# A change to a kernel

A Trainium2 kernel in raw Bass. Each change is traced through the code before it is run; then its result is given, and at the end why.

## The inputs

From the reference program:

~~~python
D_MODEL = 1024
BATCH = 1
SEQ = 256
DEPTH = 2
D_CONV_A = 512
CONV_A_WIDTH = 3
D_CONV_B = 512
CONV_B_WIDTH = 31
N_HEADS = 16
HEAD_DIM = 64
D_ATTN = N_HEADS * HEAD_DIM
BLOCK_Q = 128
N_GROUPS = 4
EXPERTS_PER_GROUP = 8
N_EXPERTS = N_GROUPS * EXPERTS_PER_GROUP
TOP_K = 2
D_EXPERT = 512
ROW_CHUNK = 256
LN_EPS = 1e-5
DEEPNORM_ALPHA = (2 * DEPTH) ** 0.25
DEEPNORM_BETA = (8 * DEPTH) ** -0.25
N_EVEN = (DEPTH + 1) // 2
N_ODD = DEPTH // 2
D_IN_EVEN = 3 * D_CONV_A + 2 * D_CONV_B
D_MIX_EVEN = D_CONV_A + D_CONV_B
N_HEADS_2 = D_MODEL // HEAD_DIM
MOBA_HEADS = N_HEADS_2 // 2
DIL_HEADS = N_HEADS_2 - MOBA_HEADS
MOBA_BLOCK = 256
MOBA_TOPK = 3
MOBA_QCHUNK = 16
DIL_PAIRS = ((128, 1), (512, 4), (2048, 16))
DIL_BLOCK = 128
NSA_HEADS = N_HEADS_2
NSA_GROUPS = 4
NSA_HPG = NSA_HEADS // NSA_GROUPS
NSA_CMP_LEN = 32
NSA_CMP_STRIDE = 16
NSA_CMP_HIDDEN = 2 * HEAD_DIM
NSA_SEL_BLOCK = 64
NSA_SEL_TOPN = 16
NSA_WINDOW = 512
NSA_WIN_BLOCK = 128
NSA_QCHUNK = 32
def setup_inputs(seed=0):
    out = dict(first_inputs(seed))
    for name, value in second_inputs(seed + 1).items():
        if name != "x":
            out[name + "_2"] = value
    return out
def setup_inputs(seed=0):
    import zlib
    import numpy as np
    out = dict(_drawn_inputs(seed))
    spreads = {}
    factors = {'even_conv_b_bias': 4.733,
     'even_norm_b_b': 8.0,
     'router_group_b': 8.0,
     'router_expert_b': 7.54,
     'norm_mix_2': 8.0,
     'norm_ffn_2': 5.122,
     'norm_ple_2': 200.0,
     'qn_moba_2': 8.0,
     'kn_moba_2': 8.0,
     'qn_dil_2': 8.0,
     'kn_dil_2': 8.0,
     'qn_nsa_2': 8.0,
     'kn_cmp_2': 88.179,
     'kn_slc_2': 8.0,
     'kn_win_2': 8.0,
     'cmp_k_pos_2': 8.0,
     'cmp_k_b1_2': 64.0,
     'cmp_k_b2_2': 170.788,
     'cmp_v_pos_2': 23.47,
     'cmp_v_b1_2': 200.0,
     'cmp_v_b2_2': 64.0}
    for name, (base, spread) in spreads.items():
        noise = np.random.default_rng([zlib.crc32(name.encode()), seed]).standard_normal(out[name].shape)
        drawn = base * np.exp(spread * noise) if base else spread * noise
        out[name] = jnp.asarray(drawn.astype(out[name].dtype))
    for name, factor in factors.items():
        out[name] = (out[name] * factor).astype(out[name].dtype)
    return out
~~~

## The kernel

This version passes the check below. Parts that the changes do not touch are left out, as marked.

~~~python
from contextlib import ExitStack
import numpy as np
import concourse.bass as bass
from concourse import mybir
F32 = mybir.dt.float32
I32 = mybir.dt.int32
U32 = mybir.dt.uint32
F32R = mybir.dt.float32r
ALU = mybir.AluOpType
ACT = mybir.ActivationFunctionType
AX = mybir.AxisListType
P = 128
S = 256
D = 1024
DC = D // P
NT = S // P
DEPTH = 2
NE = 32
NG = 4
F_E = 512
# ... lines 21 to 25 left out
ALPHA = (2 * DEPTH) ** 0.25
# ... lines 27 to 30 left out
WIN = 32
W2 = 2 * WIN
NOV = S * 2 // WIN - 1
SLOTS = 2 * S
YR = NE * WIN
# ... lines 36 to 40 left out
def host_constants():
    p = np.arange(P)[:, None]
    j = np.arange(P)[None, :]
    parts = [
        ("ident", p == j),
        ("ones", np.ones((P, P))),
# ... lines 47 to 52 stand in the diff
        ("io32m", np.broadcast_to(np.arange(NE) - 64, (P, NE))),
        ("io32", np.broadcast_to(np.arange(NE), (P, NE))),
        ("io4m", np.broadcast_to(np.arange(NG) - 64, (P, NG))),
        ("windows", np.broadcast_to(np.arange(NOV), (P, NOV))),
    ]
    at = 0
# ... lines 59 to 61 left out
    return np.concatenate([np.asarray(a, np.float32) for _, a in parts], 1)
# ... lines 63 to 89 left out
class Queue:
    def __init__(self, sem):
        self.sem, self.n, self.items, self.seen = sem, 0, [], {}
    def wait(self, *toks):
        for t in toks:
            if t is None:
                continue
            if isinstance(t, list):
                self.wait(*t)
                continue
            sem, v = t
            if self.seen.get(sem.name, 0) < v:
                self.seen[sem.name] = v
                self.items.append(("wait", sem, v))
    def op(self, fn, *toks):
        self.wait(*toks)
        self.n += 1
        self.items.append(("inc", fn, self.sem, 1))
        return self.sem, self.n
    def quiet(self, fn, *toks):
        self.wait(*toks)
        self.items.append(("plain", fn))
    def dma(self, fn, counter, *toks):
        self.wait(*toks)
        self.items.append(("inc", fn, counter.sem, 16))
        return counter.next(16)
    def last(self):
        return (self.sem, self.n) if self.n else None
# ... lines 118 to 122 left out
    def bump(self, fn, counter, *toks):
        self.wait(*toks)
        self.items.append(("inc", fn, counter.sem, 1))
# ... lines 126 to 137 left out
class Counter:
    def __init__(self, sem):
        self.sem, self.n = sem, 0
    def next(self, by):
        self.n += by
        return self.sem, self.n
def kernel_body(nc, I, out):
    ctx = ExitStack()
    with ctx:
        def sb(name, shape, dt=F32):
            return ctx.enter_context(nc.sbuf_tensor(name, shape, dt))
        def sem(name):
            return ctx.enter_context(nc.semaphore(name))
# ... lines 151 to 164 stand in the diff
        small = sb("small", [P, 1100])
        oi = sb("oi", [1, 64], I32)
        yi = sb("yi", [P, 2 * NT], U32)
        ps = [ctx.enter_context(nc.psum_tensor(f"ps{i}", [P, 512], F32)) for i in range(8)]
        ys = nc.dram_tensor("ys", [YR + SLOTS + WIN, D], F32, kind="Internal").ap()
        tv = nc.dram_tensor("tv", [2, NH, 384], F32, kind="Internal").ap()
        PE, DV, AC, PL = (Queue(sem(n)) for n in ("s_pe", "s_dve", "s_act", "s_pool"))
        SP = Queue(sem("s_sp"))
        c_in = Counter(sem("s_in"))
        c_ring = [Counter(sem(f"s_ring{i}")) for i in range(NRING)]
        c_gb = Counter(sem("s_gb"))
        c_rw = Counter(sem("s_rw"))
        c_y = [Counter(sem(f"s_y{i}")) for i in range(2)]
        c_yg = [Counter(sem(f"s_yg{i}")) for i in range(NT)]
        c_tv = Counter(sem("s_tv"))
        c_bias = [Counter(sem(f"s_bias{i}")) for i in range(3)]
        c_sm = Counter(sem("s_sm"))
        c_out = Counter(sem("s_out"))
        c_ov = [{n: Counter(sem(f"s_ov_{n}{l}")) for n in ("dma", "pe", "act", "dve", "pool", "y")} for l in range(DEPTH)]
        def C(name, rows=P):
            a, b = CONST_COLS[name]
            return cst[0:rows, a:b]
        ident, ones = C("ident"), C("ones")
# ... lines 188 to 193 left out
        class Area:
            def __init__(self):
                self.at = self.at_r = 0
            def take(self, *shape):
                v = arena[:, self.at:self.at + int(np.prod(shape))]
                self.at += int(np.prod(shape))
                assert self.at <= AW, self.at
                return shaped(v, shape)
            def take_r(self, *shape):
                v = arena_r[:, self.at_r:self.at_r + int(np.prod(shape))]
                self.at_r += int(np.prod(shape))
                assert self.at_r <= ARW, self.at_r
                return shaped(v, shape)
        sm_at = [0]
        def S_(*shape):
            n = int(np.prod(shape))
            v = small[:, sm_at[0]:sm_at[0] + n]
            sm_at[0] += n
            assert sm_at[0] <= 1100
            return shaped(v, shape)
# ... lines 214 to 221 left out
        free = [None] * 8
# ... lines 223 to 320 left out
        def transposed(src, toks):
            done = []
            for tt in range(NT):
                for h in range(2):
                    b = 2 * tt + h
                    bank = ps[b]
# ... lines 327 to 334 left out
                    oh, ol = (v[:, 4 * h:4 * h + 4, tt * P:tt * P + P] for v in (XH, XL))
# ... lines 336 to 340 left out
        def part(src, hi, lo, toks):
            t = AC.op(lambda e: e.activation(hi, src, ACT.Copy), toks)
            return DV.op(lambda e: e.tensor_tensor(lo, src, hi.bitcast(F32), ALU.subtract), t)
        def by_tokens(lhs, n_chunks, banks, toks, chunks, c0=0):
            for c in range(c0, c0 + n_chunks):
# ... lines 346 to 348 left out
                for tt in range(NT):
                    for l, w, first, last in ((lh, wl, True, False), (lh, wh, False, False), (ll, wh, False, True)):
                        for h in range(2):
# ... lines 352 to 354 left out
                            fn = lambda e, b=b, l=l[:, tt * P:tt * P + P], w=w[:, h * 512:h * 512 + 512], a=c == 0 and first, z=c == chunks - 1 and last: e.matmul(
                                ps[b][:, :], l, w, start=a, stop=z)
                            if last and ((tt == 1 and h == 1) or c == chunks - 1):
                                t = done[b] = PE.op(fn)
                            else:
# ... lines 360 to 365 stand in the diff
                PE.wait(tok, toks)
                wh, wl = (v.rearrange("p (c n) -> p c n", c=4) for v in (wh, wl))
                for i in range(n_out):
                    PE.wait(free[banks[i]])
                    o, cs_ = ps[banks[i]][:, 0:S], slice(i * P, i * P + P)
                    for c in range(4):
                        x = 4 * hf + c
                        PE.quiet(lambda e, o=o, cs_=cs_, c=c, x=x, wl=wl: e.matmul(o, wl[:, c, cs_], XH[:, x, :], start=(x == 0), stop=False))
                        PE.quiet(lambda e, o=o, cs_=cs_, c=c, x=x, wh=wh: e.matmul(o, wh[:, c, cs_], XL[:, x, :], start=False, stop=False))
                        fn = lambda e, o=o, cs_=cs_, c=c, x=x, wh=wh: e.matmul(o, wh[:, c, cs_], XH[:, x, :], start=False, stop=(x == 7))
                        if c == 3:
                            t = PE.op(fn)
                        else:
                            PE.quiet(fn)
                        if x == 7:
                            done[banks[i]] = t
                piece_free[k] = t
            return [done[b] for b in banks]
# ... lines 384 to 417 left out
        gb_free, gb_n = [None], [0]
# ... lines 419 to 435 left out
        def normalise(tt, ks, res, gb):
            km, k = ks[tt]
            k0 = DV.op(lambda e: e.scalar_tensor_tensor(R[:, tt, :], R[:, tt, :], nag[:, tt, 0:1], GB[:, 0, :], ALU.subtract, ALU.mult), km, gb)
            k = DV.op(lambda e: e.reciprocal(nrs[:, tt:tt + 1], nrs[:, tt:tt + 1]), k)
            res.append(DV.op(lambda e: e.scalar_tensor_tensor(X[:, tt, :], R[:, tt, :], nrs[:, tt:tt + 1], GB[:, 1, :], ALU.mult, ALU.add), k0, k))
        def rms_to(toks, g, after=None):
# ... lines 442 to 444 left out
            ks = [AC.op(lambda e, tt=tt: e.activation(R[:, tt, :], X[:, tt, :], ACT.Square, accum_out=ss[:, tt:tt + 1]), of_tile(toks, tt), after)
                  for tt in range(NT)]
            for tt in range(NT):
                k = DV.op(lambda e, tt=tt: e.tensor_scalar(nrs[:, tt:tt + 1], ss[:, tt:tt + 1], 1.0 / D, RMS_EPS, ALU.mult, ALU.add), ks[tt])
                k = AC.op(lambda e, tt=tt: e.activation(nrs[:, tt:tt + 1], nrs[:, tt:tt + 1], ACT.Sqrt), k)
                k = DV.op(lambda e, tt=tt: e.reciprocal(nrs[:, tt:tt + 1], nrs[:, tt:tt + 1]), k)
                res.append(DV.op(lambda e, tt=tt: e.scalar_tensor_tensor(R[:, tt, :], X[:, tt, :], nrs[:, tt:tt + 1], GB[:, 0, :], ALU.mult, ALU.mult), k, gb))
# ... lines 452 to 466 stand in the diff
        t = DV.op(lambda e: e.memset(rel[:, :], 1.0))
        AC.dma(lambda e: e.dma_start(rel[0:32, :], I["rel_bias_2"]), c_tab, t)
        k_tab = AC.dma(lambda e: e.dma_start(tables, I["bias_tables"]), c_tab)
        dummy = sb("spare", [P, 2])
# ... lines 471 to 482 stand in the diff
                t = PE.op(lambda e, a=a: e.matmul(ps[a][0:NH, 0:384], rel[:, :], tables[:, 384 * a:384 * a + 384], start=True, stop=True), k_tab, free[a])
                k = DV.op(lambda e, a=a: e.tensor_copy(tvs[:, a, :], ps[a][0:NH, 0:384]), t)
                free[a] = [k]
            PL.dma(lambda e: e.dma_start(tv.rearrange("a h c -> h a c"), tvs), c_tv, k)
            for tt in range(NT):
                for c in range(NCMP):
                    at = 768 + c * S + tt * P
                    t = PE.op(lambda e, tt=tt, c=c, at=at: e.matmul(ps[2][:, (tt * NCMP + c) * NH:(tt * NCMP + c) * NH + NH],
# ... lines 491 to 500 stand in the diff
            ac, ab, gc, sg, sq = A.take(4, S), A.take(4, S), A.take(4, S), A.take(4, S), A.take(4, S)
            ya, yb = sg, sq
            yh, yl = A.take_r(8, S), A.take_r(8, S)
            mean, var = A.take(S), A.take(S)
            z = [DV.op(lambda e: e.memset(gp[:, :, 0:30], 0.0)), DV.op(lambda e: e.memset(ap_[:, :, 0:2], 0.0))]
            kg = []
            for j in range(2):
                tv_ = by_channels(2, (4, 5), kx)
                tg = by_channels(2, (6, 7), kx)
                for h in range(2):
                    i = 2 * j + h
                    t = AC.op(lambda e, i=i, h=h: e.activation(sg[:, i, :], ps[6 + h][:, 0:S], ACT.Sigmoid), tg[h])
                    free[6 + h] = [t]
                    t = DV.op(lambda e, i=i, h=h: e.tensor_tensor(gp[:, i, 30:286], ps[4 + h][:, 0:S], sg[:, i, :], ALU.mult), t, tv_[h])
                    free[4 + h] = [t]
                    kg.append(t)
            def conv_b(i, Q):
                t = Q.op(lambda e: e.tensor_scalar(gc[:, i, :], gp[:, i, 0:S], cw[:, i, 0:1], cw[:, i, 34:35], ALU.mult, ALU.add), kg[i], z)
                yield t
                for k in range(1, 31):
# ... lines 521 to 531 stand in the diff
                t = by_channels(2, (2 * j, 2 * j + 1), kx)
                for h in range(2):
                    i = 2 * j + h
# ... lines 535 to 549 stand in the diff
                    i = 2 * j + h
                    k = AC.op(lambda e, i=i: e.activation(ab[:, i, :], ps[i][:, 0:S], ACT.Copy), t[h])
# ... lines 552 to 558 stand in the diff
                t2 = []
                for i in range(4):
                    if tap == 0:
                        t2.append(DV.op(lambda e, i=i: e.tensor_scalar(ya[:, i, :], ap_[:, i, 0:S], cw[:, i, 31:32], None, ALU.mult), ka[i], z))
                    else:
                        t2.append(DV.op(lambda e, i=i, tap=tap: e.scalar_tensor_tensor(
# ... lines 565 to 568 left out
            def sums(src, toks, bank):
                PE.wait(toks, free[bank])
# ... lines 571 to 589 left out
            ks = part(yb, yh[:, 4:8, :], yl[:, 4:8, :], ks)
            k = by_tokens(lambda c: (yh[:, c, :], yl[:, c, :]), 8, [0, 1, 2, 3], lambda c: ky if c < 4 else ks, 8)
            DV.wait((c_tv.sem, c_tv.n))
            return residual([0, 1, 2, 3], k, ALPHA, R)
# ... lines 594 to 600 stand in the diff
            Pm = A.take_r(NT, SLOTS)
            r_ = lambda at, *shape: shaped(arena_r[:, at:at + int(np.prod(shape))], shape)
            xe = [r_(1024 * i, DC, W2) for i in range(2)]
            hT = [r_(2048 + 512 * i, 4, W2) for i in range(2)]
            usb = [A.take(2 * F_E) for _ in range(2)]
            sil = [A.take(4, WIN) for _ in range(2)]
            hh = [A.take(4, WIN) for _ in range(2)]
            low = [A.take(512) for _ in range(2)]
            ysb = [A.take(D) for _ in range(2)]
# ... lines 610 to 630 stand in the diff
            goh, gt, gi = S_(NT, NG), S_(NT, NG), S_(NT)
            gl = lg[:, :, 0:NG]
            t = V(lambda e: e.tensor_reduce(gm, gl, AX.X, ALU.max), t)
            t = kgd = V(lambda e: e.tensor_tensor(gd, gl, bc(gm.unsqueeze(2), NT, NG), ALU.subtract), t)
            ka = AC.op(lambda e: e.activation(ge, gd, ACT.Exp), t)
            t = V(lambda e: e.tensor_tensor(gt, gl, bc(gm.unsqueeze(2), NT, NG), ALU.is_equal), t)
# ... lines 637 to 645 left out
            oh = [S_(NT, NE) for _ in range(2)]
            mx = [S_(NT) for _ in range(2)]
            ix = [S_(NT) for _ in range(2)]
            eq = S_(NT, NE)
            io = bc(C("io32m").unsqueeze(1), NT, NE)
            for k in range(2):
                t = V(lambda e, k=k: e.tensor_reduce(mx[k], ml, AX.X, ALU.max), t)
                t = V(lambda e, k=k: e.tensor_tensor(eq, ml, bc(mx[k].unsqueeze(2), NT, NE), ALU.is_equal), t)
                t = V(lambda e, k=k: e.tensor_tensor(eq, eq, io, ALU.mult), t)
                t = V(lambda e, k=k: e.tensor_reduce(ix[k], eq, AX.X, ALU.min), t)
                t = V(lambda e, k=k: e.tensor_tensor(oh[k], io, bc(ix[k].unsqueeze(2), NT, NE), ALU.is_equal), t)
                if k == 0:
                    t = V(lambda e: e.scalar_tensor_tensor(ml, oh[0], -BIG, ml, ALU.mult, ALU.add), t)
            M = S_(NT, NE)
# ... lines 660 to 708 stand in the diff
                k_pm.append(V(lambda e, tt=tt: e.scalar_tensor_tensor(Pm[:, tt, :], C("slot"), pk[:, 1, tt:tt + 1], Pm[:, tt, :].bitcast(F32),
                                                                      ALU.is_equal, ALU.add), a))
            k_xs = []
            for c in range(DC):
                b = c % 4
                PE.wait(free[b], k_pm, kxh, kxl)
                for i, (x, tt) in enumerate(((xl, 0), (xl, 1), (xh, 0), (xh, 1))):
                    fn = lambda e, b=b, c=c, x=x, tt=tt, i=i: e.matmul(ps[b][:, :], x[:, tt, c * P:c * P + P], Pm[:, tt, :], start=(i == 0), stop=(i == 3))
                    if i < 3:
                        PE.quiet(fn)
                    else:
                        t = PE.op(fn)
                if c % 2:
                    k = AC.op(lambda e, b=b, c=c: e.activation(XsT[:, c, 0:SLOTS], ps[b][:, :], ACT.Copy), t)
                else:
# ... lines 724 to 762 stand in the diff
            def gather(e_):
                ap = oi[0:1, e_:e_ + 1]
                PL.wait(k_oi, k_xs, kz, up_done.get(e_ - 2))
                hi, lo = xe[e_ % 2][:, :, 0:WIN], xe[e_ % 2][:, :, WIN:W2]
                def fn(e):
                    r = e.value_load(ap, min_val=0, max_val=SLOTS)
# ... lines 769 to 774 left out
            def up(e_, chunks):
                u = U[e_ % 2]
                PE.wait(xe_done[e_])
# ... lines 778 to 796 left out
            def turn(e_):
                i = e_ % 2
                tb = ps[TB][:, 0:8 * WIN].rearrange("p (m c n) -> p m c n", m=2, c=4)
                PE.wait(usb_done[e_], free[TB])
                for m in range(2):
                    for f in range(4):
                        at = m * F_E + f * P
# ... lines 804 to 812 left out
            def down(e_):
                i = e_ % 2
                PE.wait(split_done[e_])
# ... lines 816 to 830 left out
                for h in range(2):
                    k = AC.op(lambda e, h=h: e.activation(low[h][0:WIN, :], ps[YB[h]][WIN:W2, :], ACT.Copy), t, low_free[h])
                    k = low_free[h] = DV.op(lambda e, h=h: e.tensor_tensor(ysb[i][0:WIN, h * 512:h * 512 + 512], low[h][0:WIN, :], ps[YB[h]][0:WIN, :], ALU.add), k, y_done[i])
                    free[YB[h]] = [k]
                    ks.append(k)
# ... lines 836 to 842 stand in the diff
                    gather(e_ + 1)
# ... lines 844 to 855 stand in the diff
            for q in (PE, AC, DV, PL):
                q.wait(k_ofl)
            bp, ba, bv, bg = (q.branch(some) for q in (PE, AC, DV, PL))
            bs = Queue(None)
            xo, so = usb[0][:, 0:DC * WIN].rearrange("p (c n) -> p c n", c=DC), usb[0][:, 512:1024]
            ho, to, yo = usb[1][:, 0:512], usb[1][:, 512:512 + 4 * WIN].rearrange("p (c n) -> p c n", c=4), ysb[0]
            first = [q.last() for q in (PE, AC, DV, PL)] + [t for t in y_done]
            for q in (bp, ba, bv, bg, bs):
                q.wait(first, k_ofl)
# ... lines 865 to 919 left out
        def stick(toks):
            kx = transposed(X, toks)
            A = stage()
            qT, kT, oh, ol = A.take(8, S), A.take(8, S), A.take_r(8, S), A.take_r(8, S)
# ... lines 924 to 1003 left out
        def head_norm(width, gain, scale, dst, banks, tbanks, work, toks):
# ... lines 1005 to 1011 left out
            for tt in range(NT):
# ... lines 1013 to 1025 left out
                for i in range(width // P):
                    fn = lambda e, i=i, tb_=tb_, wk=wk: e.transpose(ps[tb_][:, i * P:i * P + P], wk[:, i * P:i * P + P], ident)
                    t2 = PE.op(fn, k, free[tb_])
# ... lines 1029 to 1045 left out
        def bias_loader(bias, db, heads, which):
            used = {}
            tok = {}
            def fetch(p):
# ... lines 1050 to 1052 left out
                PL.wait(used.get(p - 3))
# ... lines 1054 to 1057 left out
        def softmaxes(n_jobs, job, turned_to, scr, pT, stats):
            work, scr_free, pT_free = {}, {}, {}
            def scores(n):
# ... lines 1061 to 1064 left out
                k = DV.op(lambda e: e.tensor_tensor(s_, ps[b][:, 0:384], j["bias"][:, ::-1], ALU.add), t, j["biased"], scr_free.get(n - 4))
# ... lines 1066 to 1070 left out
                k1 = DV.op(lambda e: e.tensor_reduce(mx[:, 1:2], s_[:, 0:S], AX.X, ALU.max, negate=True), k)
                if n >= 1:
                    scale(n - 1, 0)
                k0 = DV.op(lambda e: e.tensor_reduce(mx[:, 0:1], s_[:, S:384], AX.X, ALU.max, negate=True), k)
# ... lines 1075 to 1086 left out
            def scale(n, tile):
# ... lines 1088 to 1114 left out
        def mixer_ab(toks):
            kr = rms_to(toks, I["norm_mix_2"][0])
            kx = transposed(R, kr)
            A = stage()
            qT, kT, oh, ol = A.take(8, S), A.take(8, S), A.take_r(8, S), A.take_r(8, S)
            V = R
            work = [A.take(512) for _ in range(2)]
            bias = [A.take(2, 384) for _ in range(3)]
# ... lines 1123 to 1161 left out
        def mixer_nsa(toks):
            kr = rms_to(toks, I["norm_mix_2"][1])
            kx = transposed(R, kr)
            A = stage()
            qT, oh, ol = A.take(8, S), A.take_r(8, S), A.take_r(8, S)
            early, ksT, kwT = A.take(2 * 5 * S), A.take(2, S), A.take(2, S)
            kvs_ = [shaped(early[:, 5 * S * j:5 * S * j + 5 * S], (5, S)) for j in range(2)]
            Vs, Vw = A.take(NT, S), A.take(NT, S)
            bias = [A.take(2, 384) for _ in range(3)]
            work = [A.take(768) for _ in range(2)]
# ... lines 1172 to 1177 stand in the diff
            hidk, hidv = A.take(60), A.take(60)
            hidr = shaped(early[:, 2016:2528], (4, P))
            kcT = A.take(60)
            sq60, rs60 = A.take(60), A.take(60)
            vcr = A.take(4, HD)
            pc = R[:, 0, :].rearrange("p (a b) -> p a b", b=32)
# ... lines 1184 to 1192 left out
            k_sm = PL.dma(lambda e: e.dma_start(b2b, I["cmp_v_b2_2"][0].partition_broadcast(P)), c_sm)
# ... lines 1194 to 1199 left out
            for j in range(2):
# ... lines 1201 to 1205 left out
                for h in range(2):
                    bank = ps[2 + h]
# ... lines 1208 to 1213 left out
            t, tv_ = by_token_cols([(0, 256, (4, 5)), (256, 256, (0, 1))], kx)
            ks = head_norm(256, hg[:, 6:7], 1.0, ksT, (4, 5), (6, 7), work, t)
            kvs = copied(256, lambda tt: Vs[:, tt, :], (0, 1), tv_)
            t, tv_ = by_token_cols([(0, 256, (2, 3)), (256, 256, (0, 1))], kx)
            kw = head_norm(256, hg[:, 7:8], 1.0, kwT, (2, 3), (6, 7), work, t)
# ... lines 1219 to 1229 stand in the diff
            for j in range(2):
                n, = raw_slots(1)
                b = 3 - j
# ... lines 1233 to 1252 left out
            t0 = DV.op(lambda e: e.memset(hidr, 0.0), hid_k[1])
# ... lines 1254 to 1256 left out
            for g in range(4):
                t2 = PE.op(lambda e, g=g: e.matmul(vp[:, g, :], hidr[:, g, :], w2[:, 128:192], start=True, stop=True), t, free[1])
# ... lines 1259 to 1287 left out
            t0 = DV.op(lambda e: e.memset(pc, 0.0))
# ... lines 1289 to 1331 left out
        def swiglu(layer, toks):
            kr = rms_to(toks, I["norm_ffn_2"][layer])
            kx = transposed(R, kr)
            A = stage()
# ... lines 1336 to 1338 left out
            kh, ka, used = {}, {}, [None, None]
# ... lines 1340 to 1359 left out
        def ple(layer, toks):
            kr = rms_to(toks, I["norm_ple_2"][layer])
            kx = transposed(R, kr)
            A = stage()
            G = A.take(NT, D)
            pf, ph, pl_ = A.take(2, S), A.take_r(2, S), A.take_r(2, S)
            kp = PL.dma(lambda e: e.dma_start(pf, I["p_2"][layer].rearrange("(c p) n -> p c n", p=P)), c_sm)
            kp = part(pf, ph, pl_, kp)
            k = by_tokens(lambda c: (XH[:, c, :], XL[:, c, :]), 8, [4, 5, 6, 7], kx, 8)
            ka = []
# ... lines 1370 to 1376 left out
            for tt in range(NT):
                for h in range(2):
                    b = 2 * tt + h
                    sl = slice(h * 512, h * 512 + 512)
                    t = DV.op(lambda e, tt=tt, b=b, sl=sl: e.tensor_tensor(G[:, tt, sl], G[:, tt, sl], ps[b][:, :], ALU.mult), ka[b], k[b])
# ... lines 1382 to 1389 stand in the diff
        t = layer_norm(t, gb)
        gb = load_rows(I["ln_mix_g"][1], I["ln_mix_b"][1])
        t = stick(t)
        t = layer_norm(t, gb)
        gb = load_rows(I["ln_ffn_g"][1], I["ln_ffn_b"][1])
        t = moe(1, t)
        t = layer_norm(t, gb)
        for layer in range(DEPTH):
# ... lines 1398 to 1401 left out
        for n, l in enumerate(loads):
# ... lines 1403 to 1406 left out
            if n >= NRING:
                SP.wait(loads[n - NRING]["released"])
            for view, src in l["parts"]:
                view = view(ring[:, i, :])
                SP.items.append(("inc", lambda e, view=view, src=src: e.dma_start(view, src), c_ring[i].sem, 16))
        SP.dma(lambda e: e.dma_start(out[0].rearrange("(t p) d -> p t d", p=P), X[:, :, :]), c_out, t)
        SP.wait((c_out.sem, 16))
# ... lines 1414 to 1465 left out
~~~

## The check

Each version is built for the chip and then run in the instruction-level simulator with its race detector on. The run must end, and the outputs must be finite and agree with the reference within bounds. A version can fail by a data race, a semaphore race, a deadlock, NaN or inf, wrong values, a read of memory that it has not written, or a refusal by the build. The simulator fills memory that was never written with NaN and refuses most reads of bytes that still belong to an earlier tile.

## Change 1, to the kernel above

~~~diff
--- before.py
+++ after.py
@@ -47,6 +47,8 @@
         ("before", p < j),
         ("suffix", p >= j),
         ("halves", (p // HD) == (j // HD)),
+        ("fold36", (p % 36) == np.arange(36)[None, :]),
+        ("fold48", (p % 48) == np.arange(48)[None, :]),
         ("fold", (p % WIN) == np.arange(WIN)[None, :]),
         ("strict", np.concatenate([np.where(p < j, 0.0, NEG), np.zeros((P, P)), np.where(p < j, 0.0, NEG)], 1)),
         ("slot", np.broadcast_to(np.arange(SLOTS), (P, SLOTS))),
@@ -151,14 +153,14 @@
         CW = CONSTS.shape[1]
         cst = sb("cst", [P, CW])
         X = sb("X", [P, NT, D])
-        XH = sb("XH", [P, DC, S], F32R)
-        XL = sb("XL", [P, DC, S], F32R)
+        XHL = sb("XHL", [P, 2, DC, S], F32R)
+        XH, XL = XHL[:, 0, :, :], XHL[:, 1, :, :]
         R = sb("R", [P, NT, D])
         GB = sb("GB", [P, 2, D])
         ring = sb("ring", [P, NRING, RW])
         whi = sb("whi", [P, NB, PC], F32R)
         wlo = sb("wlo", [P, NB, PC], F32R)
-        AW = 12800
+        AW = 12480
         arena = sb("arena", [P, AW])
         ARW = 5120
         arena_r = sb("arena_r", [P, ARW], F32R)
@@ -360,6 +362,23 @@
                                 PE.quiet(fn)
                 piece_free[k] = t
             return [done[b] for b in banks]
+        def small_product(w, n, bank, out, toks, dst):
+            PE.wait(toks, free[bank])
+            for c in range(DC):
+                fn = lambda e, c=c: e.matmul(ps[bank][0:2 * n, :], w[:, c, :], XHL[:, :, c, :], start=(c == 0), stop=(c == DC - 1))
+                if c < DC - 1:
+                    PE.quiet(fn)
+                else:
+                    t = PE.op(fn)
+            t = AC.op(lambda e: e.activation(dst[0:2 * n, :], ps[bank][0:2 * n, :], ACT.Copy), t)
+            free[bank] = [t]
+            for tt in range(NT):
+                for h in (1, 0):
+                    at = h * S + tt * P
+                    fn = lambda e, tt=tt, h=h, at=at: e.matmul(out[:, tt, :], dst[0:2 * n, at:at + P], C(f"fold{n}", 2 * n), start=(h == 1), stop=(h == 0))
+                    if tt and not h:
+                        return PE.op(fn)
+                    PE.quiet(fn, t)
         def by_channels(n_out, banks, toks, first=()):
             for hf in range(2):
                 wh, wl, tok, k = next_piece()
@@ -452,15 +471,19 @@
             gb_free[0] = res[-1]
             return res
         c_x, c_cst, c_tab = Counter(sem("s_x")), Counter(sem("s_cst")), Counter(sem("s_tab"))
-        k_x = [AC.dma(lambda e, tt=tt: e.dma_start(X[:, tt, :], I["x"][0, tt * P:tt * P + P, :]), c_x) for tt in range(NT)][-1:]
-        k_cst = AC.dma(lambda e: e.dma_start(cst[:, :], I["consts"]), c_cst)
+        c_id = Counter(sem("s_id"))
+        k_x = [SP.dma(lambda e, tt=tt: e.dma_start(X[:, tt, :], I["x"][0, tt * P:tt * P + P, :]), c_x) for tt in range(NT)][-1:]
+        k_cst = SP.dma(lambda e: e.dma_start(cst[:, 0:P], I["consts"][:, 0:P]), c_id)
+        k_rest = AC.dma(lambda e: e.dma_start(cst[:, P:], I["consts"][:, P:]), c_cst, k_cst)
         hg = sb("hg", [P, 8])
         cw = sb("cw", [P, 4, 37])
-        rwt, rbt = sb("rwt", [P, DEPTH, DC, 36]), sb("rbt", [P, DEPTH, 36])
+        rbt = sb("rbt", [P, DEPTH, 36])
+        rwt = GB[:, 1, 0:DEPTH * DC * 36].rearrange("p (c n) -> p c n", n=36)
+        rwhl = sb("rwhl", [P, DEPTH * DC, 72], F32R)
         rel = sb("rel", [33, NH])
         AC.dma(lambda e: e.dma_start(cw[:], I["conv_taps"]), c_in)
         AC.dma(lambda e: e.dma_start(hg[:], I["head_gains"]), c_in)
-        AC.dma(lambda e: e.dma_start(rwt[:], I["router_w"]), c_in)
+        AC.dma(lambda e: e.dma_start(rwt, I["router_w"].rearrange("p l c n -> p (l c) n")), c_in)
         k_in = AC.dma(lambda e: e.dma_start(rbt[:].rearrange("p l n -> p (l n)"), I["router_b"].rearrange("l n -> (l n)").partition_broadcast(P)), c_in)
         btab = sb("btab", [P, NT, NCMP, NH])
         tables = arena[0:33, AW - 768 - NCMP * S:AW]
@@ -471,12 +494,13 @@
         k_dummy = DV.op(lambda e: e.memset(dummy[:, :], 1.0))
         def table_of(func):
             AC.op(lambda e: e.activation(dummy[:, 1:2], dummy[:, 0:1], func), k_dummy, AC.last())
-        zeros = R[:, 1, 0:512]
-        t = PL.op(lambda e: e.memset(zeros, 0.0))
-        rest = ys[YR:, :].rearrange("r (h c) -> (r h) c", c=512)
-        for r in range(0, 2 * (SLOTS + WIN), P):
-            n = min(P, 2 * (SLOTS + WIN) - r)
-            PL.dma(lambda e, r=r, n=n: e.dma_start(rest[r:r + n, :], zeros[0:n, :]), c_tv, t)
+        def clear_rows():
+            zeros = R[:, 1, 0:512]
+            t = PL.op(lambda e: e.memset(zeros, 0.0), DV.last())
+            rest = ys[YR:, :].rearrange("r (h c) -> (r h) c", c=512)
+            for r in range(0, 2 * (SLOTS + WIN), P):
+                n = min(P, 2 * (SLOTS + WIN) - r)
+                PL.dma(lambda e, r=r, n=n: e.dma_start(rest[r:r + n, :], zeros[0:n, :]), c_tv, t)
         def bias_rows():
             tvs = R[0:NH, 0, 0:768].rearrange("p (a b) -> p a b", a=2)
             for a in range(2):
@@ -491,10 +515,9 @@
                                                                     tables[:, at:at + P], rel[:, :], start=True, stop=True), free[2])
             k = DV.op(lambda e: e.tensor_copy(btab[:, :, :, :].rearrange("p a b c -> p (a b c)"), ps[2][:, 0:NT * NCMP * NH]), t)
             free[2] = [k]
+        k_rwhl = []
         def conv_mixer():
             kx = transposed(X, k_x * 2)
-            for q in (DV, AC, PL):
-                q.wait(k_in, k_cst)
             A = stage()
             gp = A.take(4, 286)
             ap_ = A.take(4, 258)
@@ -521,11 +544,20 @@
                     t = Q.op(lambda e, k=k: e.scalar_tensor_tensor(gc[:, i, :], gp[:, i, k:k + S], cw[:, i, k:k + 1], gc[:, i, :],
                                                                    ALU.mult, ALU.add), t)
                     yield t
-            taps = zip(*(conv_b(i, DV) for i in range(4)))
+            taps = zip(*(conv_b(i, DV) for i in range(3)))
             def some_taps(n):
-                for _, four in zip(range(n), taps):
-                    ends[:] = list(four)
+                for _, three in zip(range(n), taps):
+                    ends[0:3] = list(three)
             ends = [None] * 4
+            diag = [R[:, 1, 512 + P * k:640 + P * k] for k in range(4)]
+            diag_free = {}
+            def diagonals(k0, k1):
+                for k in range(k0, k1):
+                    t = AC.op(lambda e, k=k: e.activation(diag[k % 4], ident, ACT.Copy, scale=cw[:, 3, k:k + 1]), diag_free.get(k - 4), kg[3], z)
+                    diag_free[k] = PE.op(lambda e, k=k: e.matmul(ps[7][:, 0:S], diag[k % 4], gp[:, 3, k:k + S], start=(k == 0), stop=(k == 30)), t, free[7])
+                if k1 == 31:
+                    ends[3] = AC.op(lambda e: e.activation(gc[:, 3, :], ps[7][:, 0:S], ACT.Identity, bias=cw[:, 3, 34:35]), diag_free[30])
+                    free[7] = [ends[3]]
             kc_, kb_, ka = [], [], []
             some_taps(5)
             for j in range(2):
@@ -535,15 +567,17 @@
                     k = AC.op(lambda e, i=i: e.activation(ac[:, i, :], ps[i][:, 0:S], ACT.Copy), t[h])
                     free[i] = [k]
                     kc_.append(k)
-                some_taps(5)
+                some_taps(6)
+                diagonals(8 * j, 8 * j + 8)
             for j in range(2):
-                t = by_channels(2, (4 + 2 * j, 5 + 2 * j), kx)
+                t = by_channels(2, (4, 5), kx)
                 for h in range(2):
                     i = 2 * j + h
-                    k = DV.op(lambda e, i=i: e.tensor_tensor(ap_[:, i, 2:258], ps[4 + i][:, 0:S], ac[:, i, :], ALU.mult), t[h], kc_[i])
-                    free[4 + i] = [k]
+                    k = DV.op(lambda e, i=i, h=h: e.tensor_tensor(ap_[:, i, 2:258], ps[4 + h][:, 0:S], ac[:, i, :], ALU.mult), t[h], kc_[i])
+                    free[4 + h] = [k]
                     ka.append(k)
-                some_taps(5)
+                some_taps(6)
+                diagonals(16 + 8 * j, min(24 + 8 * j, 31))
             for j in range(2):
                 t = by_channels(2, (2 * j, 2 * j + 1), kx)
                 for h in range(2):
@@ -552,7 +586,10 @@
                     free[i] = [k]
                     kb_.append(k)
                 some_taps(5)
+            clear_rows()
             bias_rows()
+            k_rwhl.append(part(rwt, rwhl[:, :, 0:36], rwhl[:, :, 36:72], k_in))
+            gb_free[0] = k_rwhl[0]
             some_taps(31)
             t = ka
             for tap in range(3):
@@ -594,7 +631,7 @@
         def moe(layer, toks):
             kx = transposed(X, toks)
             A = stage()
-            rw, rb = rwt[:, layer, :, :], rbt[:, layer, :]
+            rb = rbt[:, layer, :]
             XsT = A.take(DC, SLOTS + WIN)
             Yg = XsT.rearrange("p c s -> p (c s)")[:, 0:2 * NT * D].rearrange("p (a b) -> p a b", b=D)
             xh, xl = A.take_r(NT, D), A.take_r(NT, D)
@@ -610,21 +647,12 @@
             wov = A.take(D)
             kxh = AC.op(lambda e: e.activation(xh, X[:, :, :], ACT.Copy), toks)
             kxl = PL.op(lambda e: e.tensor_tensor(xl, X[:, :, :], xh.bitcast(F32), ALU.subtract), kxh)
-            k_rw = None
             kz = DV.op(lambda e: e.memset(XsT[:, :, SLOTS:SLOTS + WIN], 0.0))
             lp = ps[4][:, 0:72].rearrange("p (a b) -> p a b", b=36)
-            for tt in range(NT):
-                for c in range(DC):
-                    for x in (XL, XH):
-                        fn = lambda e, tt=tt, c=c, x=x: e.matmul(lp[:, tt, :], x[:, c, tt * P:tt * P + P].bitcast(F32), rw[:, c, :],
-                                                                 start=(c == 0 and x is XL), stop=(c == DC - 1 and x is XH))
-                        if tt == 1 and c == DC - 1 and x is XH:
-                            t = PE.op(fn, kx, k_rw)
-                        else:
-                            PE.quiet(fn, kx, k_rw)
+            t = small_product(rwhl[:, layer * DC:layer * DC + DC, :], 36, 5, lp, [kx, k_rwhl, k_rest], usb[0][:, 0:512])
             lg = S_(NT, 36)
             bc = lambda v, *s: v.to_broadcast([P, *s])
-            k_lg = t = DV.op(lambda e: e.tensor_tensor(lg, lp, bc(rb.unsqueeze(1), NT, 36), ALU.add), t, k_rw)
+            k_lg = t = DV.op(lambda e: e.tensor_tensor(lg, lp, bc(rb.unsqueeze(1), NT, 36), ALU.add), t, k_in)
             def V(fn, *toks):
                 return DV.op(fn, *toks)
             gm, gd, ge, gs = S_(NT), S_(NT, NG), S_(NT, NG), S_(NT)
@@ -660,49 +688,32 @@
             t = kM = V(lambda e: e.tensor_tensor(M, oh[0], oh[1], ALU.add), t)
             before = C("before")
             rk, sz, szT = ps[5][:, 0:64], ps[5][:, 64:96], ps[6][0:NE, 0:P]
-            PE.quiet(lambda e: e.matmul(rk[:, 0:NE], before, M[:, 0, :], start=True, stop=True), kM)
+            PE.wait(kM)
+            for tt in range(NT):
+                fn = lambda e, tt=tt: e.matmul(szT, M[:, tt, :], ones, start=(tt == 0), stop=(tt == 1))
+                if tt:
+                    ksT = PE.op(fn)
+                else:
+                    PE.quiet(fn)
+            PE.quiet(lambda e: e.matmul(rk[:, 0:NE], before, M[:, 0, :], start=True, stop=True))
             PE.quiet(lambda e: e.matmul(rk[:, NE:64], ones, M[:, 0, :], start=True, stop=False))
             PE.quiet(lambda e: e.matmul(rk[:, NE:64], before, M[:, 1, :], start=False, stop=True))
             for tt in range(NT):
-                PE.quiet(lambda e, tt=tt: e.matmul(sz, ones, M[:, tt, :], start=(tt == 0), stop=(tt == 1)))
-            for tt in range(NT):
-                fn = lambda e, tt=tt: e.matmul(szT, M[:, tt, :], ones, start=(tt == 0), stop=(tt == 1))
-                if tt:
-                    kr = PE.op(fn)
-                else:
-                    PE.quiet(fn)
-            w2, wt = S_(NT), S_(2, NT)
-            t = V(lambda e: e.tensor_tensor(w2, mx[1], mx[0], ALU.subtract), t)
-            ka2 = AC.op(lambda e: e.activation(w2, w2, ACT.Exp), t)
-            t = V(lambda e: e.tensor_reduce(gs, ge, AX.X, ALU.add), ka)
-            t2 = V(lambda e: e.tensor_scalar(wt[:, 0, :], w2, 1.0, None, ALU.add), ka2)
-            t = V(lambda e: e.tensor_tensor(gs, gs, wt[:, 0, :], ALU.mult), t, t2)
-            t = V(lambda e: e.reciprocal(wt[:, 0, :], gs), t)
-            k_wt = V(lambda e: e.tensor_tensor(wt[:, 1, :], wt[:, 0, :], w2, ALU.mult), t)
+                kr = PE.op(lambda e, tt=tt: e.matmul(sz, ones, M[:, tt, :], start=(tt == 0), stop=(tt == 1)))
             szs, exT, st, cx, size, ext = S_(P), S_(P), S_(NE), S_(NE), S_(NE), S_(NE)
             szs, exT = szs[0:NE, :], exT[0:NE, :]
-            t = ksz = V(lambda e: e.tensor_copy(szs, szT), kr)
-            def windows(o, i, toks):
-                t = V(lambda e: e.tensor_scalar(o, i, float(WIN), None, ALU.is_gt), toks)
-                for j in range(2, S // WIN):
-                    t = V(lambda e, j=j: e.scalar_tensor_tensor(o, i, float(WIN * j), o, ALU.is_gt, ALU.add), t)
-                return t
-            t = windows(exT, szs, t)
-            PE.quiet(lambda e: e.matmul(ps[6][:, 128:160], szs, before[0:NE, 0:NE], start=True, stop=True), ksz)
-            kp = PE.op(lambda e: e.matmul(ps[6][:, 160:192], exT, before[0:NE, 0:NE], start=True, stop=True), t)
-            t0 = V(lambda e: e.tensor_copy(size, sz))
+            t = ksz = V(lambda e: e.tensor_copy(szs, szT), ksT)
+            kp = PE.op(lambda e: e.matmul(ps[6][:, 128:160], szs, before[0:NE, 0:NE], start=True, stop=True), ksz)
+            rank, pos, pk, rr, far = S_(NT, NE), S_(NT, NE), S_(2, NT), S_(2, NT), S_(2, NT)
+            t = k_rk = V(lambda e: e.tensor_copy(rank, rk.rearrange("p (t e) -> p t e", t=NT)), kr)
+            t0 = V(lambda e: e.tensor_copy(size, sz), kr)
             k_st = V(lambda e: e.tensor_copy(st, ps[6][:, 128:160]), kp)
-            k_cx = V(lambda e: e.tensor_copy(cx, ps[6][:, 160:192]))
-            k_ext = windows(ext, size, t0)
-            rank, pos, pk, rr, far = S_(NT, NE), S_(NT, NE), S_(2, NT), S_(2, NT), S_(2, NT)
-            t = V(lambda e: e.tensor_copy(rank, rk.rearrange("p (t e) -> p t e", t=NT)))
             tp = V(lambda e: e.tensor_tensor(pos, rank, bc(st.unsqueeze(1), NT, NE), ALU.add), t, k_st)
             tq = []
             for k in range(2):
                 a = V(lambda e, k=k: e.tensor_tensor(eq, oh[k], pos, ALU.mult), tp, tq[-1:])
                 b = V(lambda e, k=k: e.tensor_reduce(pk[:, k, :], eq, AX.X, ALU.add), a)
-                a = V(lambda e, k=k: e.tensor_tensor(eq, oh[k], rank, ALU.mult), b)
-                tq.append(V(lambda e, k=k: e.tensor_reduce(rr[:, k, :], eq, AX.X, ALU.add), a))
+                tq.append(b)
             k_pm = []
             for tt in range(NT):
                 a = V(lambda e, tt=tt: e.tensor_scalar(Pm[:, tt, :], C("slot"), pk[:, 0, tt:tt + 1], None, ALU.is_equal), tq)
@@ -724,39 +735,69 @@
                     k = DV.op(lambda e, b=b, c=c: e.tensor_copy(XsT[:, c, 0:SLOTS], ps[b][:, :]), t)
                 free[b] = [k]
                 k_xs.append(k)
-            t = V(lambda e: e.tensor_copy(oi[:, 0:NE], st[0:1, :]), k_st)
-            k_oi = t
-            er = S_(2, NT)
-            for k in range(2):
-                a = V(lambda e, k=k: e.tensor_scalar(er[:, k, :], ix[k], 64.0, float(WIN), ALU.add, ALU.mult))
-                tq.append(a)
-            a = V(lambda e: e.tensor_tensor(er, er, rr, ALU.add), tq)
-            b = V(lambda e: e.tensor_scalar(far, rr, float(WIN), None, ALU.is_ge), tq)
-            c_ = V(lambda e: e.tensor_tensor(pk, pk, er, ALU.subtract), a, k_pm)
-            c_ = V(lambda e: e.tensor_scalar(pk, pk, float(YR), None, ALU.add), c_)
-            c_ = V(lambda e: e.tensor_tensor(pk, pk, far, ALU.mult), c_, b)
-            c_ = V(lambda e: e.tensor_tensor(er, er, pk, ALU.add), c_)
-            k_yi = V(lambda e: e.tensor_copy(yi[:, :].rearrange("p (a b) -> p a b", b=NT), er), c_)
-            o1, o2, o3 = A.take(NOV, NE), A.take(NOV, NE), A.take(NOV, NE)
-            o1, o2, o3 = o1[0:1, :, :], o2[0:1, :, :], o3[0:1, :, :]
-            ofl = S_(2 * NOV + 1)[0:1, :]
-            b1 = lambda v: v.to_broadcast([1, NOV, NE])
-            a = V(lambda e: e.tensor_tensor(o1, b1(C("windows", 1).unsqueeze(2)), b1(cx[0:1, :].unsqueeze(1)), ALU.subtract), k_cx)
-            b = V(lambda e: e.tensor_tensor(o2, o1, b1(ext[0:1, :].unsqueeze(1)), ALU.is_lt), a, k_ext)
-            a = V(lambda e: e.scalar_tensor_tensor(o2, o1, 0.0, o2, ALU.is_ge, ALU.mult), b)
-            b = V(lambda e: e.scalar_tensor_tensor(o1, o1, float(WIN), b1(st[0:1, :].unsqueeze(1)), ALU.mult, ALU.add), a)
-            b = V(lambda e: e.tensor_scalar(o1, o1, float(WIN - SLOTS), None, ALU.add), b)
-            b = V(lambda e: e.tensor_tensor(o1, o1, o2, ALU.mult), b)
-            b = V(lambda e: e.tensor_reduce(ofl[:, 0:NOV], o1, AX.X, ALU.add), b)
-            b = V(lambda e: e.tensor_scalar(ofl[:, 0:NOV], ofl[:, 0:NOV], float(SLOTS), None, ALU.add), b)
-            a = V(lambda e: e.tensor_tensor(o3, o2, b1(C("io32", 1).unsqueeze(1)), ALU.mult), a)
-            a = V(lambda e: e.tensor_reduce(ofl[:, NOV:2 * NOV], o3, AX.X, ALU.add), a)
-            c_ = V(lambda e: e.tensor_reduce(ofl[:, 2 * NOV:2 * NOV + 1], ext[0:1, :], AX.X, ALU.add), k_ext)
-            k_ofl = V(lambda e: e.tensor_copy(oi[:, NE:NE + 2 * NOV + 1], ofl), a, b, c_, k_oi)
-            k_al = [AC.op(lambda e, tt=tt: e.activation(R[:, tt, :], X[:, tt, :], ACT.Copy, scale=float(ALPHA))) for tt in range(NT)]
+            k_oi = V(lambda e: e.tensor_copy(oi[:, 0:NE], st[0:1, :]), k_st)
+            w2, wt = S_(NT), S_(2, NT)
+            def rest_of_routing():
+                t = V(lambda e: e.tensor_tensor(w2, mx[1], mx[0], ALU.subtract))
+                ka2 = AC.op(lambda e: e.activation(w2, w2, ACT.Exp), t)
+                t = V(lambda e: e.tensor_reduce(gs, ge, AX.X, ALU.add), ka)
+                t2 = V(lambda e: e.tensor_scalar(wt[:, 0, :], w2, 1.0, None, ALU.add), ka2)
+                yield
+                t = V(lambda e: e.tensor_tensor(gs, gs, wt[:, 0, :], ALU.mult), t, t2)
+                t = V(lambda e: e.reciprocal(wt[:, 0, :], gs), t)
+                k_wt = V(lambda e: e.tensor_tensor(wt[:, 1, :], wt[:, 0, :], w2, ALU.mult), t)
+                yield
+                def windows(o, i, toks):
+                    t = V(lambda e: e.tensor_scalar(o, i, float(WIN), None, ALU.is_gt), toks)
+                    for j in range(2, S // WIN):
+                        t = V(lambda e, j=j: e.scalar_tensor_tensor(o, i, float(WIN * j), o, ALU.is_gt, ALU.add), t)
+                    return t
+                t = windows(exT, szs, ksz)
+                kp = PE.op(lambda e: e.matmul(ps[TB][:, 448:480], exT, before[0:NE, 0:NE], start=True, stop=True), t, free[TB])
+                k_ext = windows(ext, size, t0)
+                k_cx = V(lambda e: e.tensor_copy(cx, ps[TB][:, 448:480]), kp)
+                free[TB] = [k_cx]
+                for k in range(2):
+                    a = V(lambda e, k=k: e.tensor_tensor(eq, oh[k], rank, ALU.mult), k_rk, tq[-1:])
+                    tq.append(V(lambda e, k=k: e.tensor_reduce(rr[:, k, :], eq, AX.X, ALU.add), a))
+                er = S_(2, NT)
+                for k in range(2):
+                    a = V(lambda e, k=k: e.tensor_scalar(er[:, k, :], ix[k], 64.0, float(WIN), ALU.add, ALU.mult))
+                    tq.append(a)
+                a = V(lambda e: e.tensor_tensor(er, er, rr, ALU.add), tq)
+                b = V(lambda e: e.tensor_scalar(far, rr, float(WIN), None, ALU.is_ge), tq)
+                yield
+                c_ = V(lambda e: e.tensor_tensor(pk, pk, er, ALU.subtract), a, k_pm)
+                c_ = V(lambda e: e.tensor_scalar(pk, pk, float(YR), None, ALU.add), c_)
+                c_ = V(lambda e: e.tensor_tensor(pk, pk, far, ALU.mult), c_, b)
+                yield
+                c_ = V(lambda e: e.tensor_tensor(er, er, pk, ALU.add), c_)
+                k_yi = V(lambda e: e.tensor_copy(yi[:, :].rearrange("p (a b) -> p a b", b=NT), er), c_)
+                o1, o2, o3 = A.take(NOV, NE), A.take(NOV, NE), A.take(NOV, NE)
+                o1, o2, o3 = o1[0:1, :, :], o2[0:1, :, :], o3[0:1, :, :]
+                ofl = S_(2 * NOV + 1)[0:1, :]
+                b1 = lambda v: v.to_broadcast([1, NOV, NE])
+                a = V(lambda e: e.tensor_tensor(o1, b1(C("windows", 1).unsqueeze(2)), b1(cx[0:1, :].unsqueeze(1)), ALU.subtract), k_cx)
+                yield
+                b = V(lambda e: e.tensor_tensor(o2, o1, b1(ext[0:1, :].unsqueeze(1)), ALU.is_lt), a, k_ext)
+                a = V(lambda e: e.scalar_tensor_tensor(o2, o1, 0.0, o2, ALU.is_ge, ALU.mult), b)
+                b = V(lambda e: e.scalar_tensor_tensor(o1, o1, float(WIN), b1(st[0:1, :].unsqueeze(1)), ALU.mult, ALU.add), a)
+                yield
+                b = V(lambda e: e.tensor_scalar(o1, o1, float(WIN - SLOTS), None, ALU.add), b)
+                b = V(lambda e: e.tensor_tensor(o1, o1, o2, ALU.mult), b)
+                b = V(lambda e: e.tensor_reduce(ofl[:, 0:NOV], o1, AX.X, ALU.add), b)
+                yield
+                b = V(lambda e: e.tensor_scalar(ofl[:, 0:NOV], ofl[:, 0:NOV], float(SLOTS), None, ALU.add), b)
+                a = V(lambda e: e.tensor_tensor(o3, o2, b1(C("io32", 1).unsqueeze(1)), ALU.mult), a)
+                a = V(lambda e: e.tensor_reduce(ofl[:, NOV:2 * NOV], o3, AX.X, ALU.add), a)
+                yield
+                c_ = V(lambda e: e.tensor_reduce(ofl[:, 2 * NOV:2 * NOV + 1], ext[0:1, :], AX.X, ALU.add), k_ext)
+                k_ofl = V(lambda e: e.tensor_copy(oi[:, NE:NE + 2 * NOV + 1], ofl), a, b, c_, k_oi)
+                k_al = [AC.op(lambda e, tt=tt: e.activation(R[:, tt, :], X[:, tt, :], ACT.Copy, scale=float(ALPHA))) for tt in range(NT)]
+                yield k_wt, k_yi, k_ofl, k_al
             U = [[0, 1], [2, 3]]
             TB, YB = 4, [5, 6]
-            PE.wait(k_st, k_cx)
+            PE.wait(k_st)
             up_done = {}
             y_done = [None, None]
             xe_done = {}
@@ -836,7 +877,8 @@
                 y_done[i] = PL.dma(lambda e: e.dma_start(ys[e_ * WIN:e_ * WIN + WIN, :], ysb[i][0:WIN, :]), c_y[i], ks)
             low_free = [None, None]
             free[TB] = [k_lg]
-            free[5] = free[6] = [k_st, k_cx, tp]
+            free[5] = free[6] = [k_st, t0, tp]
+            slices, late = rest_of_routing(), None
             gather(0)
             for e_ in range(NE + 1):
                 if e_ + 1 < NE:
@@ -844,12 +886,16 @@
                 if e_ < NE:
                     up(e_, range(0, 4))
                 if e_ >= 1:
+                    late = next(slices, late)
+                if e_ >= 1:
                     turn(e_ - 1)
                 if e_ < NE:
                     up(e_, range(4, 8))
                     up_out(e_)
                 if e_ >= 1:
                     down(e_ - 1)
+            assert next(slices, None) is None
+            k_wt, k_yi, k_ofl, k_al = late
             ov = c_ov[layer]
             n_ap = oi[0:1, NE + 2 * NOV:NE + 2 * NOV + 1]
             some = lambda e: e.value_load(n_ap, min_val=0, max_val=NOV) > 0
@@ -1172,6 +1218,7 @@
             scr = [work[i // 2][:, 384 * (i % 2):384 * (i % 2) + 384] for i in range(4)]
             pT = [early[:, 384 * i:384 * i + 384] for i in range(4)]
             gw = A.take(DC, 48)
+            gwhl, gsb = A.take_r(DC, 96), work[0][:, 0:512]
             cmp_ = A.take(227)
             w2, posT, cb = cmp_[:, 0:192], cmp_[:, 192:224], S_(8)
             b2b = A.take(HD)
@@ -1219,11 +1266,8 @@
             kvw = copied(256, lambda tt: Vw[:, tt, :], (0, 1), tv_)
             k_cb = DV.op(lambda e: e.tensor_copy(cb[:, 0:3], cmp_[:, 224:227]), k_sm)
             gp_ = ps[2][:, 0:96].rearrange("p (t n) -> p t n", t=NT)
-            for tt in range(NT):
-                for c in range(DC):
-                    for x in (XL, XH):
-                        t = PE.op(lambda e, tt=tt, c=c, x=x: e.matmul(gp_[:, tt, :], x[:, c, tt * P:tt * P + P].bitcast(F32), gw[:, c, :],
-                                                                      start=(c == 0 and x is XL), stop=(c == DC - 1 and x is XH)), free[2], k_sm)
+            kg = part(gw, gwhl[:, :, 0:48], gwhl[:, :, 48:96], k_sm)
+            t = small_product(gwhl, 48, 3, gp_, [kx, kg, free[2]], gsb)
             k_gt = AC.op(lambda e: e.activation(gt, gp_, ACT.Sigmoid), t)
             free[2] = [k_gt]
             hid_k = []
@@ -1382,8 +1426,8 @@
                     free[b] = [t]
                     r.append(DV.op(lambda e, tt=tt, sl=sl: e.tensor_tensor(X[:, tt, sl], X[:, tt, sl], G[:, tt, sl], ALU.add), t))
             return r
+        t = conv_mixer()
         gb = load_rows(I["ln_mix_g"][0], I["ln_mix_b"][0])
-        t = conv_mixer()
         t = layer_norm(t, gb)
         gb = load_rows(I["ln_ffn_g"][0], I["ln_ffn_b"][0])
         t = moe(0, t)
~~~

### Trace

1. The diff in order.
- Constants: `fold36`, `fold48` are added.
- Tiles: XH and XL become halves of `XHL`; AW goes from 12800 to 12480.
- `small_product` is new: it uses a given bank, an fp32 `dst`, and folding matmuls.
- Loads: X and columns 0:P of `cst` move to SP (`c_x`, new `c_id`); the other columns stay on AC (`c_cst`). `rwt` moves into GB[:,1]; `rwhl` is new.
- `clear_rows` is made a later call.
- `conv_mixer`: the wait of DV, AC and PL on `k_in, k_cst` is removed; channel chunk 3 of conv B goes to PE through `diag` and ps[7]; banks 4/5 are reused; `clear_rows` and the `rwhl` split are added.
- moe: router product, histogram order, and `rest_of_routing` in slices inside the expert loop.
- nsa: gate through `small_product`.
- `conv_mixer()` now precedes the first `load_rows`.

2. Constants and fold. Row p of the 72-row product is column p of [hi | lo] weights, and `fold36` over 72 rows adds p and p+36. The moving operand `XHL[:, :, c, :]` is 2 x 256 = 512 columns, one bank. With h=1 first (start) and h=0 last (stop), each `out[:, tt, :]` gets (XH+XL)(wh+wl). `dst` is written by AC before PE reads it, through `t`. For 48, 96 rows are used. The arithmetic closes.

3. Arena space. Conv: gp 1144, ap_ 1032, five of 1024, mean and var 512, total 7808. Tables take 768 + 15*256 = 4608 columns from 12480-4608 = 7872. No overlap among printed takes. moe: XsT 4352, usb 2048, sil and hh 512, low 1024, ysb 2048, wov 1024, total 11008; o1 to o3 add 1440, giving 12448, below 12480. In arena_r, nsa takes 4096 + 768 = 4864 of 5120. SBUF growth is 4608 - 2304 + 336 - 1280 = 1360 bytes per partition; the total cannot be formed from the printed lines.

4. Loads on SP. `c_id` gets one DMA and `k_cst` is (s_id, 16). `c_x` gets two, and the token is the 32. SP queues its ring loads afterwards. `k_rest` waits `k_cst` on AC, and SP needs nothing from AC for these loads, so no cycle forms. `c_in` gets four DMAs: cw 16, hg 32, rwt 48, rbt 64; `k_in` is (s_in, 64).

5. Who waits for `k_in` before `cw` is read? The removed lines were `for q in (DV, AC, PL): q.wait(k_in, k_cst)`. The first reader is `conv_b(i, DV)`: `e.tensor_scalar(gc[:, i, :], gp[:, i, 0:S], cw[:, i, 0:1], cw[:, i, 34:35], ...), kg[i], z`. For i=0, `kg[0]` is the DV product of ps[4] and sg, which waits on the AC Sigmoid and the PE tokens of `by_channels`. `z` is two DV memsets. None of these names s_in.

6. Could the order arrive indirectly? The PE tokens carry `kx`, from `transposed(X, k_x * 2)` (s_x), and the weight pieces (s_ring). AC issues the cw DMA on its own queue before the Sigmoid, but that orders only the issue. The Trainium skill's DMA page says the ordering an author has is the completion semaphore, and that nothing orders DMAs across the engines. Thus having `kg[0]` gives no completion of the cw DMA. The ring pieces travel on SP under other semaphores and do not cover it either.

7. Are there later waits on `k_in` in program order? `k_rwhl.append(part(rwt, ..., k_in))` puts one on AC after `bias_rows()`. `part` then makes DV wait that AC token. By then `some_taps(5)` has run once, `some_taps(6)` four times and `some_taps(5)` twice, so DV has issued all 31 taps for i=0..2 (5+6+6+6+6 = 29, then the rest). `diagonals` has issued all of k=0..30 on AC, each with `scale=cw[:, 3, k:k + 1]` and tokens `diag_free.get(k - 4), kg[3], z`. So AC reads cw unordered too, and the bias `cw[:, 3, 34:35]` as well. The bodies of `stage` and `next_piece` are left out; no printed line gives them this token.

8. What does the run see? The cw load is small, behind X, the identity and the remaining constants. The first tap comes after sixteen transposes and several weight pieces, so the bytes have probably landed. The unordered write and read remain for the detector.

9. `ident` on AC in `diagonals`: the transposes by PE already need it. The line with that wait is in the left-out part of `transposed`; AC follows PE tokens there. The other constants wait for `k_rest` on PE in moe, which DV inherits through `t`.

10. diag. Slots 0..3 are R[:,1,512:1024]. k=4 waits diag_free[0]; k=30 waits diag_free[26]. `clear_rows` uses R[:,1,0:512] and `bias_rows` R[:,0,0:768], so these are disjoint. ps[7] waits free[7], set by the last Sigmoid; later banks are 0 to 5, so its accumulation is undisturbed. Closed.

11. rwt in GB. It is 576 columns of 1024. `part` reads it, and `gb_free[0] = k_rwhl[0]` is the DV token after the AC one. `load_rows` now comes after. Its body is left out, but the variable serves this purpose.

12. moe slices. There are eight bare yields and a ninth with the tuple; `next(slices, late)` is called at e_=1..32, so the ninth at e_=9 stays in `late`. The assert holds. The exT matmul writes ps[4] columns 448:480 after free[4], and `turn` waits `k_cx` through free[TB]. szT is in bank 6 while PE writes bank 5; `k_rk` and `t0` wait `kr`. Both close.

13. Weighing. The unordered accesses to `cw` (DMA write against DV tap reads and AC scale reads) are met first, in conv_mixer, and exist on every schedule. Stale NaN reads would need a late DMA and are less likely. The forecast is a data race on cw.

Verdict before the run: it fails with a data race (chance of passing: 10 in 100).

### Result

The version failed with a data race.

~~~text
RaceCondition: Single-core race (core 0)
READ(cw) without proper synchronization with prior op WRITE(cw) that updates s_in to 16, but this READ only waited on s_in >= 0. The prior op is SDMA packets on HWDGE queue of Activation (qActDynamicHW) engines 0,1,2,3,4,5,6,7,8,9,10,11,12,13,14,15 (#1 on engine 0).
Prior Instruction I-7201 : ACT DMACopy out=[dt.float32@cw_set:[[148, 128], [1, 148]]] in=[dt.float32@in_conv_taps_set:[[148, 128], [1, 148]]] queue=qActDynamicHW mode=Copy oob_is_err=True cce_op=AluOpType.bypass single_packet=False ant_dge_precooked=True  update:S[s_in]+=16
Current Instruction I-11964 : DVE TensorScalarPtr wait:S[s_dve]>=16 out=[dt.float32@arena_set+4224:[[12480, 128], [1, 256]]] in=[dt.float32@arena_set:[[12480, 128], [1, 256]], dt.float32@cw_set:[[148, 128], [1, 1]], dt.float32@cw_set+34:[[148, 128], [1, 1]]] op0=AluOpType.mult reverse0=False op1=AluOpType.add reverse1=False apply_transpose=False is_tensor_scalar_addr=False is_scalar_tensor_tensor=False is_tensor_tensor_scan=False negate_second_output=False  update:S[s_dve]++1
~~~

## Trying a fix

Steps 5 to 7 found this fault: WRITE(cw) is the first c_in load, raising s_in to 16; the DVE read pairs gp with cw+0 and cw+34, conv_b's first tap, at s_in >= 0. DV and AC need k_in before the taps. The split load leaves ones, in columns P:, under k_rest, and the fix adds that wait in sums as a precaution.

~~~diff
--- before.py
+++ after.py
@@ -559,4 +559,6 @@
                     ends[3] = AC.op(lambda e: e.activation(gc[:, 3, :], ps[7][:, 0:S], ACT.Identity, bias=cw[:, 3, 34:35]), diag_free[30])
                     free[7] = [ends[3]]
+            for q in (DV, AC):
+                q.wait(k_in)
             kc_, kb_, ka = [], [], []
             some_taps(5)
@@ -605,5 +607,5 @@
             ky = part(ya, yh[:, 0:4, :], yl[:, 0:4, :], ky)
             def sums(src, toks, bank):
-                PE.wait(toks, free[bank])
+                PE.wait(toks, free[bank], k_rest)
                 for i in range(4):
                     fn = lambda e, i=i: e.matmul(ps[bank][:, 0:S], ones, src[:, i, :], start=(i == 0), stop=(i == 3))
~~~

All four c_in loads are counted in k_in, so DV taps and AC diagonal scales follow the whole cw write. Their DMAs are issued earlier on AC and depend on nothing later, so no cycle forms. The wait in sums covers its likely use of ones, and later work inherits it through PE. No space or semaphore total moves. Unprinted readers of the split constants, and the new gate and routing orders, remain the risk, a moderate one. Chance of passing: 82 in 100.

The patched version passed the check.

The run confirms that the patched version, not run on a chip, has no race on `cw`. It cures that fault. The use of `ones` in `sums` is not merely likely, as the try puts it: the context lines of the fix's diff show its matmul reading `ones`, which now arrives with the load that `k_rest` counts. No printed line before it names `k_rest` on PE, but PE waits in `bias_rows` for `k_tab`, which counts later loads on the same AC queue, and no run tested that hunk alone. The taps now wait for the `hg`, `rwt` and `rbt` loads too, so their overlap with those loads is given up; a separate semaphore for `cw` would keep it.

## Why change 1 failed

The deciding rule is the Trainium skill's DMA page: a load's data has landed only at the full completion count, and issue order on AC gives no landing. Before the change, `for q in (DV, AC, PL): q.wait(k_in, k_cst)` protected these reads. The `bias=cw[:, 3, 34:35]` read follows the restored wait on the AC queue.

By the DMA page a chip has the same gap: a late load would give stale taps. The load probably lands early, so harm would be rare; not run.

The trace in hindsight. The forecast before the run of change 1 was right, and by the reported cause. Steps 5 and 6 decided it, and both hold. The recounted numbers hold: 7808, 12448, 4864, 1360 bytes, 29 taps then two, slices ending at `e_` 9.

Step 9 closed too early: "The other constants wait for `k_rest` on PE in moe" leaves open any reader of `ones` before `moe`. The fix's diff shows that `sums`, called in `conv_mixer`, is such a reader; it was not run alone without a wait of its own, and the patched version adds a `k_rest` wait. Steps 7, 9 and 11 leaned on left-out bodies. The result settles the doubt in step 7: nothing hidden gave DVE an `s_in` wait before the first tap.

To carry over. When a change deletes or moves a queue-wide wait for setup loads, list each tile those loads fill and find, on every engine that reads it, a completion wait that covers it before the first read, direct or inherited through another engine's token; issuing the load earlier on some queue does not by itself count.
